# A change to a kernel

A Trainium2 kernel in raw Bass. Each change is traced through the code before it is run; then its result is given, and at the end why.

## The inputs

From the reference program:

~~~python
D_MODEL = 2048
BATCH = 1
SEQ = 512
DEPTH = 1
HEAD_DIM = 128
MIX_WIDTH = D_MODEL
N_RET_HEADS = MIX_WIDTH // HEAD_DIM // 2
N_DIFF_HEADS = MIX_WIDTH // HEAD_DIM // 2
RET_DK = HEAD_DIM
RET_DV = HEAD_DIM
RET_WIDTH = N_RET_HEADS * RET_DV
DIFF_DQK = HEAD_DIM // 2
DIFF_DV = HEAD_DIM
DIFF_WIDTH = N_DIFF_HEADS * DIFF_DV
D_FF = 4 * D_MODEL
RET_CHUNK = 128
Q_BLOCK = 128
ROPE_THETA = 500000.0
RET_THETA = 10000.0
DIFF_ROT_DIM = DIFF_DQK // 4
NORM_EPS = 1e-6
GN_EPS = 1e-5
IN_SPLITS = (RET_WIDTH, RET_WIDTH, RET_WIDTH, RET_WIDTH,
             N_DIFF_HEADS * 2 * DIFF_DQK, N_DIFF_HEADS * 2 * DIFF_DQK, DIFF_WIDTH)
IN_WIDTH = sum(IN_SPLITS)
kernel_name = "hybrid_retention_diffattn_block"
_drawn_inputs = setup_inputs
def setup_inputs(seed: int = 0) -> dict:
    key = jax.random.key(seed)
    ks = jax.random.split(key, 18)
    f32 = jnp.float32
    x = jax.random.normal(ks[0], (BATCH, SEQ, D_MODEL), f32)
    c = jax.random.normal(ks[1], (BATCH, D_MODEL), f32)
    w_ada = jax.random.normal(ks[2], (DEPTH, D_MODEL, 6 * D_MODEL), f32) * (0.5 * D_MODEL ** -0.5)
    b_ada = jax.random.normal(ks[3], (DEPTH, 6 * D_MODEL), f32) * 0.02
    norm1_w = 1.0 + 0.05 * jax.random.normal(ks[4], (DEPTH, D_MODEL), f32)
    norm2_w = 1.0 + 0.05 * jax.random.normal(ks[5], (DEPTH, D_MODEL), f32)
    w_in = jax.random.normal(ks[6], (DEPTH, D_MODEL, IN_WIDTH), f32) * D_MODEL ** -0.5
    ret_gn_w = 1.0 + 0.05 * jax.random.normal(ks[7], (DEPTH, RET_WIDTH), f32)
    diff_lq1 = 0.1 * jax.random.normal(ks[8], (DEPTH, DIFF_DQK), f32)
    diff_lk1 = 0.1 * jax.random.normal(ks[9], (DEPTH, DIFF_DQK), f32)
    diff_lq2 = 0.1 * jax.random.normal(ks[10], (DEPTH, DIFF_DQK), f32)
    diff_lk2 = 0.1 * jax.random.normal(ks[11], (DEPTH, DIFF_DQK), f32)
    diff_subln_w = 1.0 + 0.05 * jax.random.normal(ks[12], (DEPTH, DIFF_WIDTH), f32)
    w_out = jax.random.normal(ks[13], (DEPTH, MIX_WIDTH, D_MODEL), f32) * MIX_WIDTH ** -0.5
    w_mlp1 = jax.random.normal(ks[14], (DEPTH, D_MODEL, D_FF), f32) * D_MODEL ** -0.5
    w_mlp2 = jax.random.normal(ks[15], (DEPTH, D_FF, D_MODEL), f32) * D_FF ** -0.5
    final_norm_w = 1.0 + 0.05 * jax.random.normal(ks[16], (D_MODEL,), f32)
    return {"x": x, "c": c, "w_ada": w_ada, "b_ada": b_ada, "norm1_w": norm1_w,
            "norm2_w": norm2_w, "w_in": w_in, "ret_gn_w": ret_gn_w,
            "diff_lq1": diff_lq1, "diff_lk1": diff_lk1, "diff_lq2": diff_lq2,
            "diff_lk2": diff_lk2, "diff_subln_w": diff_subln_w, "w_out": w_out,
            "w_mlp1": w_mlp1, "w_mlp2": w_mlp2, "final_norm_w": final_norm_w}
def setup_inputs(seed=0):
    import zlib
    import numpy as np
    out = dict(_drawn_inputs(seed))
    spreads = {}
    factors = {'norm1_w': 3.733,
     'ret_gn_w': 8.0,
     'diff_lq1': 5.977,
     'diff_lk1': 64.0,
     'diff_lq2': 64.0,
     'diff_subln_w': 32.2,
     'norm2_w': 8.0,
     'diff_lk2': 8.0}
    for name, (base, spread) in spreads.items():
        noise = np.random.default_rng([zlib.crc32(name.encode()), seed]).standard_normal(out[name].shape)
        drawn = base * np.exp(spread * noise) if base else spread * noise
        out[name] = __import__('jax').numpy.asarray(drawn.astype(out[name].dtype))
    for name, factor in factors.items():
        out[name] = (out[name] * factor).astype(out[name].dtype)
    return out
~~~

## The kernel

This version passes the check below. Parts that the changes do not touch are left out, as marked.

~~~python
from contextlib import ExitStack
import numpy as np
import concourse.bass as bass
from concourse import mybir
F32 = mybir.dt.float32
F32R = mybir.dt.float32r
BF16 = mybir.dt.bfloat16
ALU = mybir.AluOpType
ACT = mybir.ActivationFunctionType
AX_X = mybir.AxisListType.X
P128 = 128
D = 2048
TOK = 512
KT = D // P128
TB = TOK // P128
HD = 128
NRET = 8
NDIF = 8
DQK = HD // 2
FF = 4 * D
HALF = D // 2
# ... lines 22 to 24 left out
QK_SCALE = float(DQK) ** -0.5
SQUARE_TOP = 1.8446e19
MEAN_TOP = 2.658e36
FLOOR = -3.0e38
LN_SCALE = 2.0 ** -64
BLOCKS = 8
# ... lines 31 to 38 stand in the diff
C_DIF = FIRST + 6 * EARLY + 8 * (NRET - 1 - EARLY)
C_OUT = C_DIF + 6 * NDIF
# ... lines 41 to 50 stand in the diff
    return slice(NORM_BLOCKS[n - 1][0], NORM_BLOCKS[n - 1][-1] + 1)
def half_tokens(part):
# ... lines 53 to 62 stand in the diff
COLS_6, COLS_8, COLS_LAST = sum(ADA_6), sum(ADA_8), sum(ADA_LAST)
C_LOOP = EARLY * COLS_6
# ... lines 65 to 73 stand in the diff
STRIPS = 1280
ROWS = [0, 128, 384, 768]
V_B1, V_B, V_N1, V_N2, V_FIN, V_HEAD = 0, 32, 96, 112, 128, 144
N_VEC = 160
class Count:
    def __init__(self, base, *terms):
        self.base, self.terms = base, terms
    def __add__(self, n):
        return Count(self.base + n, *self.terms)
    def value(self, per=1, add=0):
        total = self.base // per + add
        for factor, register in self.terms:
            assert factor % per == 0
            total = (factor // per) * register + total
        return total
    def place(self, ring):
        assert all(factor % ring == 0 for factor, _ in self.terms)
        return self.base % ring
    def above(self, n):
        return bool(self.terms) or self.base >= n
def ada_place(a):
    if not a.above(A_RET):
        return a.base % NADA_1, a.base // NADA_1 + 1
    return a.place(NADA), a.value(NADA, 1 + -(-A_RET // NADA_1) - A_RET // NADA)
def made(s):
    if s.above(FIRST):
        return s.value(1, 1 - len(WHOLE))
    return SPLIT.index(s.base) + 1
def w_place(s):
    return (s + (KT - len(WHOLE))).place(NW) if s.above(FIRST) else SPLIT.index(s.base) % NW
# ... lines 104 to 109 left out
def block_kernel(nc, x_t, c, ada, weights, vecs, lams, rot, decay, ident_in, mask_in, out):
    with ExitStack() as ctx:
        def sb(name, shape, dt=F32):
            return ctx.enter_context(nc.sbuf_tensor(name, shape, dt))
        def sem(name):
            return ctx.enter_context(nc.semaphore(name))
        raw = sb("raw", [P128, NRAW, CHUNK])
        w_hi = sb("w_hi", [P128, NW, CHUNK], F32R)
        w_lo = sb("w_lo", [P128, NW, CHUNK], F32R)
        act_hi = sb("act_hi", [P128, KT, TOK], F32R)
        act_lo_at = ExitStack()
        act_lo = act_lo_at.enter_context(nc.sbuf_tensor("act_lo", [P128, KT, TOK], F32R))
        act_lo_at.close()
        rows_out = sb("rows_out", [P128, TB, D])
        xy = sb("xy", [P128, KT, TOK])
        vec = sb("vec", [P128, N_VEC])
        ones = sb("ones", [P128, P128])
        inv_hd = sb("inv_hd", [P128, P128], F32R)
        ident_r = sb("ident_r", [P128, P128], F32R)
        inv_d = sb("inv_d", [P128, 1])
        ident = ident_r[:].bitcast(F32)
        ln_shift = sb("ln_shift", [P128, 1])
        minus_half = sb("minus_half", [P128, TB])
# ... lines 133 to 142 stand in the diff
        v_mean = sb("v_mean", [P128, TB])
        neg_lam = sb("neg_lam", [P128, 1])
        def in_turn(*groups):
            made = []
            for i, group in enumerate(groups):
                stack = ctx if i == len(groups) - 1 else ExitStack()
                made += [stack.enter_context(nc.sbuf_tensor(name, shape, dt)) for name, shape, dt in group]
# ... lines 150 to 153 left out
        sq, sq_head, ve = in_turn([("sq", pair, F32)], [("sq_head", row, F32), ("ve", row, F32)])
        hf, o_sb, sq_hi = in_turn([("hf", pair, F32)], [("o_sb", row, F32), ("sq_hi", row, F32R)])
        rot_a, rot_b = sb("rot_a", row), sb("rot_b", row)
        ssq, rs0 = in_turn([("ssq", row, F32)], [("rs0", row, F32)])
        r_all, rs1 = in_turn([("r_all", row, F32)], [("rs1", row, F32)])
        sq_lo = sb("sq_lo", row, F32R)
        ssq, rs0, r_all, rs1 = ssq[:], rs0[:], r_all[:], rs1[:]
# ... lines 161 to 171 stand in the diff
        q_hi = sbh("q_hi", [P128, TOK], F32R)
        q_lo = sbh("q_lo", [P128, TOK], F32R)
        k_hi = sbh("k_hi", [P128, TOK], F32R)
        k_lo = sbh("k_lo", [P128, TOK], F32R)
        v_sb = sbh("v_sb", [P128, TOK])
        v_tok = sbh("v_tok", [P128, TB, P128])
        strips = sbh("strips", [P128, STRIPS])
        prob = sbh("prob", [P128, 2, STRIPS])
# ... lines 180 to 187 stand in the diff
        mask = sbh("mask", [P128, TOK], BF16)
        top = sbh("top", [P128, 8])
        ntop = sbh("ntop", [P128, 8])
        total = sbh("total", [P128, 8])
# ... lines 192 to 201 left out
        bank = [ctx.enter_context(nc.psum_tensor(f"bank{i}", [P128, TOK], F32)) for i in range(8)]
        ps_a, ps_b, ps_c, ps_d = bank[4:8]
        c_landed, vec_landed = sem("c_landed"), sem("vec_landed")
        lam_landed, ident_landed, mask_landed = sem("lam_landed"), sem("ident_landed"), sem("mask_landed")
# ... lines 206 to 217 stand in the diff
        spread_done, r_all_ready = sem("spread_done"), sem("r_all_ready")
        hf_ready, h_ready = sem("hf_ready"), sem("h_ready")
        act_hi_ready, act_ready = sem("act_hi_ready"), sem("act_ready")
# ... lines 221 to 246 left out
        def _(sp):
            def load_raw(s):
                r = s.place(NRAW)
                before = s + -NRAW
                if not s.terms and before.base in WHOLE:
                    sp.wait_ge(chunk_done, before.base + 1)
                elif s.above(NRAW):
                    sp.wait_ge(lo_ready, made(before))
                sp.dma_start(raw[:, r], weights[s.value()]).then_inc(raw_landed[r], 16)
            def load_ada(a):
                r = ada_place(a)[0]
# ... lines 258 to 283 stand in the diff
            with sp.Fori(EARLY + 1, NRET) as h:
                load_phase(h, Count(C_DIF - 8 * NRET, (8, h)), ADA_8)
            sp.wait_ge(k_ready, NRET)
            sp.dma_start(rot_sb[:, 0], rot[1, 0]).then_inc(rot_landed, 16)
            sp.dma_start(rot_sb[:, 1], rot[1, 1]).then_inc(rot_landed, 16)
# ... lines 289 to 292 left out
            for s in range(C_OUT, C_MLP):
                if C_OUT + 4 <= s < C_OUT + 12:
                    p = s - C_OUT - 4
                    sp.wait_ge(act_ready, KT + 2 * p + 2)
                    sp.dma_start(xy[:, 2 * p:2 * p + 2], x_t[:, 2 * p:2 * p + 2]).then_inc(x_landed[p], 16)
# ... lines 298 to 305 stand in the diff
            for tb in range(TB):
                if tb < 3:
                    sp.wait_ge(scaled_v, tb + 1)
                else:
                    sp.wait_ge(scaled_s, 1)
                sp.dma_start(out[tb * P128:(tb + 1) * P128, :], rows_out[:, tb]).then_inc(out_written, 16)
            sp.wait_ge(out_written, 16 * TB)
        @block.tensor
        def _(pe):
            def split_products(pairs, s, done=chunk_done):
                w = w_place(s)
                pe.wait_ge(hi_ready, made(s))
                for i, acc, hi, lo, first, _, ready in pairs:
                    if ready is not None:
                        pe.wait_ge(*ready)
                    stationary = w_hi[:, w, i * P128:(i + 1) * P128]
                    pe.matmul(acc, stationary, hi, start=first, stop=False)
                    pe.matmul(acc, stationary, lo, start=False, stop=False)
                pe.wait_ge(lo_ready, made(s))
                for i, acc, hi, _, _, last, _ in pairs:
                    mm = pe.matmul(acc, w_lo[:, w, i * P128:(i + 1) * P128], hi, start=False, stop=last)
                if done is not None:
                    mm.then_inc(done, 1)
            def tile_chunk(s, b, half):
                split_products([(i, bank[b][:], act_hi[:, 8 * half + i], act_lo[:, 8 * half + i],
# ... lines 331 to 338 stand in the diff
                for i in range(BLOCKS):
                    mm = pe.matmul(bank[i][:], raw[:, k % NRAW, i * P128:(i + 1) * P128], xy[:, k],
                                   start=k == 0, stop=k == KT - 1)
                mm.then_inc(chunk_done, 1)
# ... lines 343 to 376 left out
            def token_sums(n):
                pe.wait_ge(ssq_ready, NORM_SQUARES[n - 1])
                for tb in NORM_BLOCKS[n - 1]:
                    mm = pe.matmul(ps_a[:, tb:tb + 1], ssq[:, tb * P128:(tb + 1) * P128], inv_d[:], start=True, stop=True)
                mm.then_inc(mean_done, 1)
# ... lines 382 to 447 left out
            def project(h, s0, slots, stage):
                for j in range(slots):
                    late = j == 0 and stage is ret_stage
                    if j in stage and not late:
# ... lines 452 to 473 stand in the diff
                project(h, Count(C_DIF - 8 * NRET, (8, h)), 8, ret_stage)
            project(NRET, Count(C_DIF), 6, ret_stage)
# ... lines 476 to 553 left out
        def _(act):
            def round_w(s):
                r, w = s.place(NRAW), w_place(s)
                act.wait_ge(raw_landed[r], 16 * s.value(NRAW, 1))
                before = w_before(s)
                if before is not None:
                    act.wait_ge(chunk_done, before)
                nc.scalar.activation(w_hi[:, w], raw[:, r], ACT.Copy).then_inc(hi_ready, 1)
            def spread(n):
                act.wait_ge(spread_done, n)
                cols = norm_tokens(n)
                nc.scalar.activation(r_all[:, cols], ps_b[:, cols], ACT.Copy).then_inc(r_all_ready, 1)
# ... lines 566 to 571 stand in the diff
            def modulated_hi_part(k, part):
                cols = half_tokens(part)
                act.wait_ge(*((hf_half_ready, k + 1) if part == 0 else (hf_ready, KT + k + 1)))
                nc.scalar.activation(act_hi[:, k, cols], hf[:, k % 2, cols], ACT.Identity, bias=modr[:, 1, k:k + 1])\
                    .then_inc(act_hi_half_ready if part == 0 else act_hi_ready, 1)
            def square_part(part):
# ... lines 578 to 593 stand in the diff
                act.wait_ge(chunk_done, s_end.value())
                if not isinstance(h, int) or h > 0:
                    act.wait_ge(v_turned, h)
                nc.scalar.activation(v_sb[:], bank[2][:], ACT.Copy).then_inc(v_ready, 1)
            def round_rotated(n, to):
                act.wait_ge(rotated, n)
                nc.scalar.activation(to[:], rot_a, ACT.Copy).then_inc(rotated_hi, 1)
# ... lines 601 to 651 left out
            def head(h, s0, slots, stage):
                for j in range(slots):
# ... lines 654 to 658 left out
                    if j == 2:
                        round_rotated(2 * h + 1, q_hi)
# ... lines 661 to 698 stand in the diff
                head(h, Count(C_DIF - 8 * NRET, (8, h)), 8, ret_stage)
            head(NRET, Count(C_DIF), 6, ret_stage)
# ... lines 701 to 791 left out
        def _(dve):
            def rest_w(s):
# ... lines 794 to 831 stand in the diff
                dve.wait_ge(act_hi_ready, 2 * KT * n + k + 1)
                nc.vector.scalar_tensor_tensor(act_lo[:, k], hf[:, k % 2], shift, act_hi[:, k].bitcast(F32),
                                               ALU.add, ALU.subtract).then_inc(act_ready, 1)
            def whole_rest(k):
                dve.wait_ge(h_ready, WHOLE.index(k) + 1)
                dve.wait_ge(act_hi_ready, k + 1)
# ... lines 838 to 844 stand in the diff
                nc.vector.scalar_tensor_tensor(hf[:, k % 2, cols], xy[:, k, cols], amul[:, 1, k:k + 1], r_all[:, cols],
                                               ALU.mult, ALU.mult).then_inc(hf_half_ready if part == 0 else hf_ready, 1)
            def modulated_rest_part(k, part):
                cols = half_tokens(part)
                dve.wait_ge(*((act_hi_half_ready, k + 1) if part == 0 else (act_hi_ready, 2 * KT + k + 1)))
# ... lines 850 to 852 left out
            def residual_part(part):
                m, cols = KT - 1, half_tokens(part)
                dve.wait_ge(*((tile_half_done, 1) if part == 0 else (chunk_done, C_MLP)))
                nc.vector.scalar_tensor_tensor(xy[:, m, cols], bank[3 + 4 * part][:, cols], modr[:, 0, m:m + 1], xy[:, m, cols],
                                               ALU.mult, ALU.add).then_inc(bank_free[3] if part == 0 else x_last_ready, 1)
# ... lines 858 to 875 stand in the diff
                    if not is_k:
                        dve.wait_ge(k_ready, h)
                dve.wait_ge(rot_landed, 64 if dif else 32)
# ... lines 879 to 891 left out
            def rotate_q(h, s_end, dif):
                rotate(h, bank[0], s_end, q_read, 0, dif)
            def rotate_k(h, s_end, dif):
                rotate(h, bank[1], s_end, k_read, 1, dif)
# ... lines 896 to 968 left out
            def combine(hp):
                dve.wait_ge(second_ready, hp - NRET + 1)
                for ib in range(TB):
                    cols = slice(ROWS[ib], ROWS[ib] + (ib + 1) * P128)
# ... lines 973 to 975 left out
            def diff_strips(hp):
                dve.wait_ge(diff_turned, hp - NRET + 1)
                for acc, at, n in ((ps_a, STRIP[0], 512), (ps_b, STRIP[1], 384), (ps_c, STRIP[2], 384)):
# ... lines 979 to 995 stand in the diff
                    if j == 1:
                        means_of_v(h - 1)
                    rest_w(s0 + (j + 1))
# ... lines 999 to 1001 left out
                    if j == 2:
                        rotate_q(h, s0 + 2, dif)
                    if j == 4:
# ... lines 1005 to 1017 stand in the diff
                        tops1(h - 1)
                    if j == 1:
# ... lines 1020 to 1035 left out
                    if j == 5:
                        var_eps(h - 1)
            nc.vector.memset(ones[:], 1.0).then_inc(const_ready, 1)
# ... lines 1039 to 1077 stand in the diff
                                                            ALU.mult, ALU.add, lam_sum[:, e:e + 1])
# ... lines 1079 to 1092 stand in the diff
                head_ret(h, Count(C_DIF - 8 * NRET, (8, h)), ADA_8)
            head_ret(NRET, Count(C_DIF), ADA_LAST, dif=True)
            dve.wait_ge(modr_ready, NRET)
            nc.vector.scalar_tensor_tensor(amul[:, 1], modr[:, 2], 1.0, vec[:, V_N2:V_N2 + KT], ALU.add, ALU.mult)\
                .then_inc(scale_ready, 1)
# ... lines 1098 to 1147 left out
            for g in range(1, 4):
                for t in range(4):
# ... lines 1150 to 1152 left out
                    for half in range(2 if (g, t) != (1, 0) else 1):
                        rest_w(Count(C_OUT + 8 * g + 2 * t + half + (1 if (g, t) != (1, 0) else 2)))
                    residual_out(m, Count(C_OUT + 2 * m + 2))
# ... lines 1156 to 1166 stand in the diff
            sum_square_part(0)
            token_mean(2)
            rest_w(Count(C_MLP))
# ... lines 1170 to 1290 left out
    first = [0, NRET, 2 * NRET] + [3 * NRET + h for h in range(EARLY + 1)]
# ... lines 1292 to 1301 left out
    cols = w_ada.T.reshape(6, KT, P128, 2, HALF).transpose(0, 1, 3, 2, 4)
    first = np.stack([cols[1], cols[0]], axis=1).reshape(-1, P128, HALF)
# ... lines 1304 to 1338 left out
    rows = np.arange(P128)
# ... lines 1340 to 1359 left out
~~~

## The check

Each version is built for the chip and then run in the instruction-level simulator with its race detector on. The run must end, and the outputs must be finite and agree with the reference within bounds. A version can fail by a data race, a semaphore race, a deadlock, NaN or inf, wrong values, a read of memory that it has not written, or a refusal by the build. The simulator fills memory that was never written with NaN and refuses most reads of bytes that still belong to an earlier tile.

## Change 1, to the kernel above

~~~diff
--- before.py
+++ after.py
@@ -31,8 +31,8 @@
 CHUNK = BLOCKS * P128
 NRAW = 4
 NW = 2
-NADA = 4
-NADA_1 = 6
+NADA = 2
+NADA_1 = 3
 MLP_GROUPS = FF // P128 // BLOCKS
 EARLY = 4
 FIRST = KT
@@ -41,10 +41,12 @@
 C_MLP = C_OUT + 2 * KT
 PER_GROUP = 4 * BLOCKS
 N_CHUNKS = C_MLP + PER_GROUP * MLP_GROUPS
-A_RET = 4 * KT
-N_ADA = 12 * KT
+A_RET = 2 * KT
 NORM_BLOCKS = ((0, 1, 2, 3), (0, 1), (2, 3), (0, 1, 2, 3))
-NORM_SQUARES = (KT, 2 * KT, 2 * KT + 1, 3 * KT + 1)
+PE_SQUARES = (1, 4, 7, 10, 13)
+DVE_SQUARES = tuple(m for m in range(KT) if m not in PE_SQUARES)
+FIRST_SUMS = len(DVE_SQUARES) - 1
+NORM_SQUARES = tuple(FIRST_SUMS + n for n in (0, KT, KT + 1, 2 * KT + 1))
 def norm_tokens(n):
     return slice(NORM_BLOCKS[n - 1][0] * P128, (NORM_BLOCKS[n - 1][-1] + 1) * P128)
 def norm_columns(n):
@@ -53,10 +55,12 @@
     return slice(part * TOK // 2, (part + 1) * TOK // 2)
 def squares(m):
     return m + (1 if m >= 2 * KT else 0)
+def square_sums(m):
+    return squares(m) - KT + FIRST_SUMS
 def ada_phase(h):
     if not isinstance(h, int):
-        return Count(A_RET + 2 * (C_LOOP - COLS_8 * (EARLY + 1)), (2 * COLS_8, h))
-    return Count(A_RET + 2 * (COLS_6 * (h - 1) if h <= EARLY else C_LAST))
+        return Count(A_RET + C_LOOP - COLS_8 * (EARLY + 1), (COLS_8, h))
+    return Count(A_RET + (COLS_6 * (h - 1) if h <= EARLY else C_LAST))
 ADA_6 = (0, 1, 1, 2, 0, 1)
 ADA_8 = (1,) * 8
 ADA_LAST = (0, 1, 1, 2, 0, 0)
@@ -65,9 +69,7 @@
 C_LAST = C_LOOP + (NRET - 1 - EARLY) * COLS_8
 C_GATE2 = C_LAST + COLS_LAST
 assert C_GATE2 == 3 * KT
-K_GROUPS = ((0,),) + tuple((k, k + 1) for k in range(1, KT - 1, 2)) + ((KT - 1,),)
-GROUP_OF = {k: g for g, ks in enumerate(K_GROUPS) for k in ks}
-WHOLE = tuple(range(1, KT, 2))
+WHOLE = tuple(range(1, KT - 1, 2))
 SPLIT = tuple(k for k in range(KT) if k not in WHOLE)
 Y_SPLITS = ((2, 3, 4), (5, 6, 7), (8, 9), (10, 11, 12), (13, 14), (), (15,))
 STRIP = [0, 512, 896, 1152]
@@ -133,10 +135,8 @@
         mod1 = sb("mod1", [P128, KT, 2])
         modr = sb("modr", [P128, 4, KT])
         amul = sb("amul", [P128, 2, KT])
-        part1 = sb("part1", [P128, KT, 2, 2])
-        sum1 = sb("sum1", [P128, 2, 2])
-        partr = sb("partr", [P128, 8, 2])
-        sumr = sb("sumr", [P128, 8])
+        part1 = sb("part1", [P128, 2])
+        partr = sb("partr", [P128, 8])
         tok_v = sb("tok_v", [P128, TB])
         tok_r = sb("tok_r", [P128, TB])
         v_sum = sb("v_sum", [P128, TB])
@@ -161,11 +161,11 @@
         sq_head, ve, o_sb, sq_hi, sq_lo = sq_head[:], ve[:], o_sb[:], sq_hi[:], sq_lo[:]
         rot_a, rot_b = rot_a[:], rot_b[:]
         def square_at(m):
-            return hf[:, m % 2] if m < KT and m % 4 >= 2 else sq[:, m % 2]
+            return rows_out[:, m // 4, m % 4 * TOK:(m % 4 + 1) * TOK] if m < KT else sq[:, m % 2]
         heads = ExitStack()
         def sbh(name, shape, dt=F32):
             return heads.enter_context(nc.sbuf_tensor(name, shape, dt))
-        ada_sb = sbh("ada_sb", [P128, NADA, HALF])
+        ada_sb = sbh("ada_sb", [P128, NADA, D])
         silu_c = sbh("silu_c", [P128, D])
         rot_sb = sbh("rot_sb", [P128, 2, TOK])
         decay_sb = sbh("decay_sb", [P128, TOK])
@@ -180,8 +180,8 @@
         def ada_at(r):
             if r < NADA:
                 return ada_sb[:, r]
-            return prob[:].rearrange("p a b -> p (a b)")[:, (r - NADA) * HALF:(r - NADA + 1) * HALF]
-        early = prob[:].rearrange("p a b -> p (a b)")[:, (NADA_1 - NADA) * HALF:]
+            return prob[:].rearrange("p a b -> p (a b)")[:, (r - NADA) * D:(r - NADA + 1) * D]
+        early = prob[:].rearrange("p a b -> p (a b)")[:, (NADA_1 - NADA) * D:]
         lam_in = early[:, 0:4 * DQK].rearrange("p (a b) -> p a b", a=4)
         lam_prod = early[:, 4 * DQK:6 * DQK].rearrange("p (a b) -> p a b", a=2)
         mask_f = early[:, 6 * DQK:6 * DQK + P128]
@@ -206,12 +206,14 @@
         rot_landed, decay_landed = sem("rot_landed"), sem("decay_landed")
         raw_landed = [sem(f"raw_landed{i}") for i in range(NRAW)]
         ada_landed = [sem(f"ada_landed{i}") for i in range(NADA_1)]
+        half_landed = [sem(f"half_landed{i}") for i in range(4)]
         x_landed = [sem(f"x_landed{i}") for i in range(KT // 2)]
         hi_ready, lo_ready, chunk_done = sem("hi_ready"), sem("lo_ready"), sem("chunk_done")
         const_ready, setup_ready = sem("const_ready"), sem("setup_ready")
-        silu_ready, dot_done = sem("silu_ready"), sem("dot_done")
-        mod_summed, mod_ready, scale_ready = sem("mod_summed"), sem("mod_ready"), sem("scale_ready")
-        modr_summed, modr_ready = sem("modr_summed"), sem("modr_ready")
+        c_spread, silu_ready = sem("c_spread"), sem("silu_ready")
+        half_dotted, dot_done = sem("half_dotted"), sem("dot_done")
+        scale_ready, modr_ready = sem("scale_ready"), sem("modr_ready")
+        first_done = sem("first_done")
         lam_dotted, lam_exped, lam_ready = sem("lam_dotted"), sem("lam_exped"), sem("lam_ready")
         sq_ready, ssq_ready = sem("sq_ready"), sem("ssq_ready")
         mean_done, tok_v_ready, tok_r_ready = sem("mean_done"), sem("tok_v_ready"), sem("tok_r_ready")
@@ -258,26 +260,38 @@
                 ring = NADA if a.above(A_RET) else NADA_1
                 if a.above(ring):
                     sp.wait_ge(dot_done, a.value(1, 1 - ring))
-                sp.dma_start(ada_at(r), ada[a.value()]).then_inc(ada_landed[r], 16)
+                rows = ada.rearrange("(r h) p d -> r p h d", h=2)[a.value()]
+                sp.dma_start(ada_at(r).rearrange("p (h d) -> p h d", h=2), rows).then_inc(ada_landed[r], 16)
+            def load_ada_half(i):
+                to = ada_at(i // 2)[:, i % 2 * HALF:(i % 2 + 1) * HALF]
+                sp.dma_start(to, ada[i]).then_inc(half_landed[i], 16)
             def load_phase(h, s0, slots):
                 part = 0
                 for j in range(len(slots)):
                     load_raw(s0 + (j + 2))
-                    for _ in range(2 * slots[j]):
+                    for _ in range(slots[j]):
                         load_ada(ada_phase(h) + part)
                         part += 1
                     if j == 2 and (not isinstance(h, int) or h < NRET):
                         sp.wait_ge(strips_ready, h)
                         sp.dma_start(decay_sb[:], decay[h]).then_inc(decay_landed, 16)
-            sp.dma_start(silu_c[:], c.partition_broadcast(P128)).then_inc(c_landed, 16)
             for p in range(KT // 2):
                 sp.dma_start(xy[:, 2 * p:2 * p + 2], x_t[:, 2 * p:2 * p + 2]).then_inc(x_landed[p], 16)
             for k in range(KT):
-                for a in range(4 * k, 4 * k + 4):
-                    load_ada(Count(a))
-                    if a % 4 == 2:
-                        load_raw(Count(k))
+                if k == 0:
+                    for i in range(4):
+                        load_ada_half(i)
+                else:
+                    for e in range(2):
+                        load_ada(Count(2 * k + e))
+                load_raw(Count(k))
+                if k == 1:
+                    sp.dma_start(lam_in, lams.partition_broadcast(P128)).then_inc(lam_landed, 16)
+                    sp.dma_start(mask_f, mask_in).then_inc(mask_landed, 16)
             load_raw(Count(FIRST))
+            sp.dma_start(rot_sb[:, 0], rot[0, 0]).then_inc(rot_landed, 16)
+            sp.dma_start(rot_sb[:, 1], rot[0, 1]).then_inc(rot_landed, 16)
+            sp.dma_start(decay_sb[:], decay[0]).then_inc(decay_landed, 16)
             load_raw(Count(FIRST + 1))
             for h in range(1, EARLY + 1):
                 load_phase(h, Count(FIRST + 6 * (h - 1)), ADA_6)
@@ -298,8 +312,8 @@
                 load_raw(Count(s))
                 m = (s - C_OUT - 4) // 2
                 if s % 2 == C_OUT % 2 and 4 <= m < 12:
-                    for a in range(4):
-                        load_ada(Count(A_RET + 2 * C_GATE2 + 4 * (m - 4) + a))
+                    for a in range(2):
+                        load_ada(Count(A_RET + C_GATE2 + 2 * (m - 4) + a))
             with sp.Fori(0, (N_CHUNKS - C_MLP) // 4) as i:
                 for j in range(4):
                     load_raw(Count(C_MLP + j, (4, i)))
@@ -331,8 +345,42 @@
                                  half == 0 and i == 0, half == 1 and i == BLOCKS - 1, None)
                                 for i in range(BLOCKS)], s)
             def first_chunk(k):
-                split_products([(i, bank[i][:], act_hi[:, k], act_lo[:, k], k == 0, k == KT - 1,
-                                 (act_ready, SPLIT.index(k) + 1) if i == 0 else None) for i in range(BLOCKS)], Count(k))
+                w = w_place(Count(k))
+                def product(i, weight, moving, start=False, stop=False):
+                    return pe.matmul(bank[i][:], weight[:, w, i * P128:(i + 1) * P128], moving[:, k], start=start, stop=stop)
+                pe.wait_ge(hi_ready, made(Count(k)))
+                pe.wait_ge(act_hi_ready, k + 1)
+                for i in range(BLOCKS):
+                    product(i, w_hi, act_hi, start=k == 0)
+                pe.wait_ge(act_ready, SPLIT.index(k) + 1)
+                if k < KT - 1:
+                    for i in range(BLOCKS):
+                        product(i, w_hi, act_lo)
+                    pe.wait_ge(lo_ready, made(Count(k)))
+                    for i in range(BLOCKS):
+                        mm = product(i, w_lo, act_hi)
+                    mm.then_inc(chunk_done, 1)
+                else:
+                    pe.wait_ge(lo_ready, made(Count(k)))
+                    for i in range(BLOCKS):
+                        product(i, w_hi, act_lo)
+                        product(i, w_lo, act_hi, stop=True).then_inc(*((first_done, 1) if i < BLOCKS - 1 else (chunk_done, 1)))
+            def spread_c():
+                pe.wait_ge(c_landed, 16)
+                for i in range(4):
+                    pe.matmul(bank[i][:], ones[0:1], silu_c[0:1, i * TOK:(i + 1) * TOK], start=True, stop=True)\
+                        .then_inc(c_spread, 1)
+            def first_sums():
+                for n, m in enumerate(PE_SQUARES + (None,)):
+                    if m is None:
+                        pe.wait_ge(ssq_ready, FIRST_SUMS)
+                    else:
+                        pe.wait_ge(sq_ready, m + 1)
+                    for tb in range(TB):
+                        tokens = slice(tb * P128, (tb + 1) * P128)
+                        mm = pe.matmul(ps_a[:, tb:tb + 1], ssq[:, tokens] if m is None else square_at(m)[:, tokens], inv_d[:],
+                                       start=n == 0 and tb == 0, stop=m is None, skip_group_check=True)
+                mm.then_inc(mean_done, 1)
             def whole_chunk(k):
                 pe.wait_ge(raw_landed[k % NRAW], 16 * (k // NRAW + 1))
                 pe.wait_ge(h_ready, WHOLE.index(k) + 1)
@@ -452,22 +500,26 @@
                         stage[j](h - 1)
                     if j % 2 == 0:
                         pe.wait_ge((q_read, k_read, v_ready, gate_ready)[j // 2], h)
+                    if isinstance(h, int) and h == 1 and j == 1:
+                        pe.wait_ge(act_ready, KT)
                     tile_chunk(s0 + j, j // 2, j % 2)
                     if late:
                         if isinstance(h, int) and h == 1:
                             pe.wait_ge(gate_ready, 1 + EARLY)
                         stage[j](h - 1)
             pe.wait_ge(const_ready, 4)
-            token_sums(1)
+            spread_c()
+            first_sums()
             token_spread(1)
-            pe.wait_ge(r_all_ready, 1)
+            pe.wait_ge(silu_ready, 4)
             for k in range(KT):
                 if k in WHOLE:
                     whole_chunk(k)
                 else:
                     first_chunk(k)
             pe.wait_ge(setup_ready, 2)
-            pe.wait_ge(act_ready, KT)
+            pe.wait_ge(act_ready, len(SPLIT) + sum(k < KT // 2 for k in WHOLE))
+            pe.wait_ge(r_all_ready, 1)
             for h in range(1, EARLY + 1):
                 project(h, Count(FIRST + 6 * (h - 1)), 6, ret_stage)
             with pe.Fori(EARLY + 1, NRET) as h:
@@ -566,6 +618,8 @@
             def modulated_hi(n, k):
                 act.wait_ge(hf_ready, KT * n + k + 1)
                 shift = mod1[:, k, 1:2] if n == 0 else modr[:, 1, k:k + 1]
+                if n == 0:
+                    act.wait_ge(dot_done, 2 * k + 2)
                 if n == 0 and k in WHOLE:
                     nc.scalar.activation(xy[:, k], hf[:, k % 2], ACT.Identity, bias=shift).then_inc(h_ready, 1)
                 nc.scalar.activation(act_hi[:, k], hf[:, k % 2], ACT.Identity, bias=shift).then_inc(act_hi_ready, 1)
@@ -578,16 +632,15 @@
                 m = 2 * KT - 1
                 cols = half_tokens(part)
                 act.wait_ge(*((bank_free[3], 4) if part == 0 else (x_last_ready, 1)))
-                act.wait_ge(ssq_ready, m - 1)
+                act.wait_ge(ssq_ready, square_sums(m) - 1)
                 nc.scalar.activation(sq[:, m % 2, cols], xy[:, KT - 1, cols], ACT.Square).then_inc(sq_ready, 1)
             def square_x(m, x_wait):
                 act.wait_ge(*x_wait)
-                ring = 4 if m < KT else 2
-                if m % KT >= ring:
-                    act.wait_ge(ssq_ready, squares(m) - ring + 1)
+                if m >= KT and m % KT >= 2:
+                    act.wait_ge(ssq_ready, square_sums(m) - 1)
                 nc.scalar.activation(square_at(m), xy[:, m % KT], ACT.Square).then_inc(sq_ready, 1)
-            def take_gate(h, source, s_end):
-                act.wait_ge(chunk_done, s_end.value())
+            def take_gate(h, source, done, count):
+                act.wait_ge(done, count)
                 to = xy[:, NRET + h] if isinstance(h, int) else xy[:, bass.ds(h + NRET, 1)].squeeze(1)
                 nc.scalar.activation(to, source[:], ACT.Silu).then_inc(gate_ready, 1)
             def take_v(h, s_end):
@@ -661,38 +714,33 @@
                     if j == 4:
                         round_rotated(2 * h + 2, k_hi)
                 if slots == 8:
-                    take_gate(h, bank[3], s0 + 8)
+                    take_gate(h, bank[3], chunk_done, (s0 + 8).value())
+            act.dma_start(silu_c[0:1], c.partition_broadcast(1)).then_inc(c_landed, 16)
             act.dma_start(vec[:], vecs).then_inc(vec_landed, 16)
             act.dma_start(v_tok[:, 0], ident_in).then_inc(ident_landed, 16)
-            act.dma_start(lam_in, lams.partition_broadcast(P128)).then_inc(lam_landed, 16)
-            act.dma_start(mask_f, mask_in).then_inc(mask_landed, 16)
-            act.wait_ge(c_landed, 16)
-            nc.scalar.activation(silu_c[:], silu_c[:], ACT.Silu).then_inc(silu_ready, 1)
             for m in range(KT):
                 square_x(m, (x_landed[m // 2], 16))
-            act.dma_start(rot_sb[:, 0], rot[0, 0]).then_inc(rot_landed, 16)
-            act.dma_start(rot_sb[:, 1], rot[0, 1]).then_inc(rot_landed, 16)
-            act.dma_start(decay_sb[:], decay[0]).then_inc(decay_landed, 16)
-            if 0 in SPLIT:
-                round_w(Count(0))
-            spread(1)
-            for g, ks in enumerate(K_GROUPS):
-                for k in ks:
-                    modulated_hi(0, k)
-                for k in K_GROUPS[g + 1] if g + 1 < len(K_GROUPS) else ():
-                    if k in SPLIT:
-                        round_w(Count(k))
-                if g == 5:
+                if m % 2 == 1 and m < 8:
+                    i = m // 2
+                    act.wait_ge(c_spread, i + 1)
+                    nc.scalar.activation(silu_c[:, i * TOK:(i + 1) * TOK], bank[i][:], ACT.Silu).then_inc(silu_ready, 1)
+            round_w(Count(0))
+            for k in range(KT):
+                modulated_hi(0, k)
+                if k == 0:
+                    spread(1)
+                if k + 1 in SPLIT:
+                    round_w(Count(k + 1))
+                if k == 9:
                     act.wait_ge(lam_dotted, 1)
                     nc.scalar.activation(lam_exp[:], lam_sum[:], ACT.Exp).then_inc(lam_exped, 1)
             round_w(Count(FIRST))
             round_rotated(1, q_hi)
+            round_rotated(2, k_hi)
             act.wait_ge(act_ready, KT)
-            for h in range(2):
-                take_gate(h, bank[3 + h], Count(FIRST))
-            round_rotated(2, k_hi)
-            for h in range(2, EARLY + 1):
-                take_gate(h, bank[3 + h], Count(FIRST))
+            for h in range(EARLY):
+                take_gate(h, bank[3 + h], first_done, 4 + h)
+            take_gate(EARLY, bank[3 + EARLY], chunk_done, FIRST)
             for h in range(1, EARLY + 1):
                 head(h, Count(FIRST + 6 * (h - 1)), 6, ret_stage)
             with act.Fori(EARLY + 1, NRET) as h:
@@ -794,38 +842,42 @@
                 r, w = s.place(NRAW), w_place(s)
                 dve.wait_ge(hi_ready, made(s))
                 nc.vector.tensor_tensor(w_lo[:, w], raw[:, r], w_hi[:, w].bitcast(F32), ALU.subtract).then_inc(lo_ready, 1)
-            def dot_ada(a, to):
+            def dot_ada(a, to, start=0.0):
                 r, landed = ada_place(a)
                 dve.wait_ge(ada_landed[r], 16 * landed)
-                half = a.base % 2
-                nc.vector.tensor_tensor_reduce(ada_at(r), ada_at(r), silu_c[:, half * HALF:(half + 1) * HALF],
-                                               1.0, 0.0, ALU.mult, ALU.add, to).then_inc(dot_done, 1)
-            def dots1(k, e):
-                dot_ada(Count(4 * k + e), part1[:, k, e // 2, e % 2:e % 2 + 1])
-            def modulation1(g):
-                ks = slice(K_GROUPS[g][0], K_GROUPS[g][-1] + 1)
-                n = len(K_GROUPS[g])
-                dve.wait_ge(dot_done, 4 * ks.stop)
-                nc.vector.tensor_tensor(sum1[:, 0:n], part1[:, ks, :, 0], part1[:, ks, :, 1], ALU.add).then_inc(mod_summed, 1)
-                dve.wait_ge(mod_summed, g + 1)
-                bias = vec[:, V_B1 + 2 * ks.start:V_B1 + 2 * ks.stop].rearrange("p (a b) -> p a b", b=2)
-                nc.vector.tensor_tensor(mod1[:, ks], sum1[:, 0:n], bias, ALU.add).then_inc(mod_ready, 1)
-                dve.wait_ge(mod_ready, g + 1)
-                nc.vector.scalar_tensor_tensor(amul[:, 0, ks], mod1[:, ks, 0], 1.0,
-                                               vec[:, V_N1 + ks.start:V_N1 + ks.stop], ALU.add, ALU.mult)\
-                    .then_inc(scale_ready, 1)
+                nc.vector.tensor_tensor_reduce(ada_at(r), ada_at(r), silu_c[:], 1.0, start, ALU.mult, ALU.add, to)\
+                    .then_inc(dot_done, 1)
+            def dot1(k, e):
+                col = V_B1 + 2 * k + e
+                dot_ada(Count(2 * k + e), mod1[:, k, e:e + 1], vec[:, col:col + 1])
+            def half_dot(e, half):
+                dve.wait_ge(half_landed[2 * e + half], 16)
+                cols = slice(half * HALF, (half + 1) * HALF)
+                if half:
+                    dve.wait_ge(half_dotted, e + 1)
+                start, to = (part1[:, e:e + 1], mod1[:, 0, e:e + 1]) if half else (vec[:, V_B1 + e:V_B1 + e + 1], part1[:, e:e + 1])
+                nc.vector.tensor_tensor_reduce(ada_at(e)[:, cols], ada_at(e)[:, cols], silu_c[:, cols], 1.0, start,
+                                               ALU.mult, ALU.add, to).then_inc(dot_done if half else half_dotted, 1)
+            def scale1(k):
+                dve.wait_ge(dot_done, 2 * k + 1)
+                nc.vector.scalar_tensor_tensor(amul[:, 0, k:k + 1], mod1[:, k, 0:1], 1.0, vec[:, V_N1 + k:V_N1 + k + 1],
+                                               ALU.add, ALU.mult).then_inc(scale_ready, 1)
             def token_mean(n):
                 dve.wait_ge(mean_done, n)
                 cols = norm_columns(n)
                 nc.vector.tensor_scalar(tok_v[:, cols], ps_a[:, cols], NORM_EPS, None, ALU.add).then_inc(tok_v_ready, 1)
             def normed(n, k):
-                dve.wait_ge(scale_ready, GROUP_OF[k] + 1 if n == 0 else len(K_GROUPS) + 1)
-                dve.wait_ge(r_all_ready, 3 if n else 1)
-                if k >= 2 and n == 0 and k in WHOLE:
+                dve.wait_ge(scale_ready, k + 1 if n == 0 else KT + 1)
+                if n == 0 and k == 0:
+                    dve.wait_ge(spread_done, 1)
+                else:
+                    dve.wait_ge(r_all_ready, 3 if n else 1)
+                if k >= 2 and n == 0 and k - 2 in WHOLE:
                     dve.wait_ge(act_hi_ready, k - 1)
                 elif k >= 2:
                     dve.wait_ge(act_ready, 2 * KT + k - 1 if n else SPLIT.index(k - 2) + 1)
-                nc.vector.scalar_tensor_tensor(hf[:, k % 2], xy[:, k], amul[:, n, k:k + 1], r_all, ALU.mult, ALU.mult)\
+                roots = ps_b[:] if n == 0 and k == 0 else r_all
+                nc.vector.scalar_tensor_tensor(hf[:, k % 2], xy[:, k], amul[:, n, k:k + 1], roots, ALU.mult, ALU.mult)\
                     .then_inc(hf_ready, 1)
             def modulated_rest(n, k):
                 shift = mod1[:, k, 1:2] if n == 0 else modr[:, 1, k:k + 1]
@@ -838,7 +890,7 @@
                 nc.vector.tensor_tensor(act_lo[:, k], xy[:, k], act_hi[:, k].bitcast(F32), ALU.subtract).then_inc(act_ready, 1)
             def normed_part(k, part):
                 cols = half_tokens(part)
-                dve.wait_ge(scale_ready, len(K_GROUPS) + 1)
+                dve.wait_ge(scale_ready, KT + 1)
                 dve.wait_ge(r_all_ready, 2 + part)
                 if k >= 2:
                     dve.wait_ge(*((act_half_ready, k - 1) if part == 0 else (act_ready, 2 * KT + k - 1)))
@@ -858,18 +910,29 @@
             def sum_square_part(part):
                 m, cols = 2 * KT - 1, half_tokens(part)
                 dve.wait_ge(sq_ready, m + 1 + part)
-                dve.wait_ge(ssq_ready, m)
+                dve.wait_ge(ssq_ready, square_sums(m) + part)
                 nc.vector.tensor_tensor(ssq[:, cols], ssq[:, cols], sq[:, m % 2, cols], ALU.add).then_inc(ssq_ready, 1)
             def sum_square(m):
                 dve.wait_ge(sq_ready, squares(m) + 1)
                 if m % KT:
-                    dve.wait_ge(ssq_ready, squares(m))
+                    dve.wait_ge(ssq_ready, square_sums(m))
                     nc.vector.tensor_tensor(ssq, ssq, square_at(m), ALU.add).then_inc(ssq_ready, 1)
                 else:
                     nc.vector.tensor_copy(ssq, square_at(m)).then_inc(ssq_ready, 1)
+            def first_square_sums():
+                dve.wait_ge(sq_ready, DVE_SQUARES[1] + 1)
+                nc.vector.tensor_tensor(ssq, square_at(DVE_SQUARES[0]), square_at(DVE_SQUARES[1]), ALU.add)\
+                    .then_inc(ssq_ready, 1)
+                for n, m in enumerate(DVE_SQUARES[2:]):
+                    dve.wait_ge(sq_ready, m + 1)
+                    dve.wait_ge(ssq_ready, n + 1)
+                    nc.vector.tensor_tensor(ssq, ssq, square_at(m), ALU.add).then_inc(ssq_ready, 1)
             def rotate(h, src, s_end, read, is_k, dif):
                 n = 2 * h + is_k
-                dve.wait_ge(chunk_done, s_end.value())
+                if isinstance(h, int) and h == 0:
+                    dve.wait_ge(first_done, is_k + 1)
+                else:
+                    dve.wait_ge(chunk_done, s_end.value())
                 if is_k:
                     dve.wait_ge(q_ready, h + 1)
                 if not isinstance(h, int) or h > 0:
@@ -979,17 +1042,13 @@
                     op = nc.vector.tensor_copy(strips[:, at:at + n], acc[:, 0:n])
                 op.then_inc(strips_ready, 1)
             def modulation_rest(a, part):
-                for e in range(2):
-                    dot_ada(a + e, partr[:, part, e:e + 1])
-            def modulation_sum(n, col, width, dots):
+                dot_ada(a, partr[:, part:part + 1])
+            def modulation_sum(col, width, dots):
                 dve.wait_ge(dot_done, dots)
-                nc.vector.tensor_tensor(sumr[:, 0:width], partr[:, 0:width, 0], partr[:, 0:width, 1], ALU.add)\
-                    .then_inc(modr_summed, 1)
-                dve.wait_ge(modr_summed, n)
                 flat = modr[:].rearrange("p a b -> p (a b)")
                 to = flat[:, bass.ds(col, width)] if not isinstance(col, int) else flat[:, col:col + width]
                 bias = vec[:, bass.ds(col + V_B, width)] if not isinstance(col, int) else vec[:, V_B + col:V_B + col + width]
-                nc.vector.tensor_tensor(to, sumr[:, 0:width], bias, ALU.add).then_inc(modr_ready, 1)
+                nc.vector.tensor_tensor(to, partr[:, 0:width], bias, ALU.add).then_inc(modr_ready, 1)
             def head_ret(h, s0, slots, dif=False):
                 part = 0
                 for j in range(len(slots)):
@@ -1005,13 +1064,13 @@
                         var_eps(h - 1)
                         rotate_k(h, s0 + 4, dif)
                     for _ in range(slots[j]):
-                        modulation_rest(ada_phase(h) + 2 * part, part)
+                        modulation_rest(ada_phase(h) + part, part)
                         part += 1
                     if j == 0:
                         decay_strips(h - 1)
-                first, end = ada_phase(h), ada_phase(h) + 2 * sum(slots)
-                col = COLS_8 * h + (C_LOOP - COLS_8 * (EARLY + 1)) if not isinstance(h, int) else (first.base - A_RET) // 2
-                modulation_sum(h, col, sum(slots), end.value())
+                first, end = ada_phase(h), ada_phase(h) + sum(slots)
+                col = COLS_8 * h + (C_LOOP - COLS_8 * (EARLY + 1)) if not isinstance(h, int) else first.base - A_RET
+                modulation_sum(col, sum(slots), end.value())
             def head_dif(h, s0):
                 for j in range(6):
                     if j == 0:
@@ -1039,39 +1098,36 @@
             nc.vector.memset(inv_d[:], 1.0 / D).then_inc(const_ready, 1)
             dve.wait_ge(const_ready, 1)
             nc.vector.tensor_scalar(inv_hd[:], ones[:], 1.0 / HD, None, ALU.mult).then_inc(const_ready, 1)
-            for m in range(KT):
-                sum_square(m)
             dve.wait_ge(ident_landed, 16)
             nc.vector.tensor_copy(ident_r[:], v_tok[:, 0]).then_inc(const_ready, 1)
+            first_square_sums()
             dve.wait_ge(vec_landed, 16)
-            dve.wait_ge(silu_ready, 1)
-            dots1(0, 0)
+            dve.wait_ge(silu_ready, 4)
+            half_dot(0, 0)
+            half_dot(0, 1)
+            scale1(0)
             token_mean(1)
-            dots1(0, 1)
-            dots1(0, 2)
-            dots1(0, 3)
-            modulation1(0)
-            for g, ks in enumerate(K_GROUPS):
-                dots = [(k, e) for k in (K_GROUPS[g + 1] if g + 1 < len(K_GROUPS) else ()) for e in range(4)]
-                for k in ks:
-                    normed(0, k)
-                for k, e in dots[:2]:
-                    dots1(k, e)
-                for k in ks:
-                    if k in SPLIT:
-                        modulated_rest(0, k)
-                for k in ks:
-                    if k in SPLIT:
-                        rest_w(Count(k))
-                for k, e in dots[2:]:
-                    dots1(k, e)
-                if dots:
-                    modulation1(g + 1)
-                if g == 1:
+            dve.wait_ge(tok_r_ready, 1)
+            half_dot(1, 0)
+            half_dot(1, 1)
+            for k in range(KT):
+                normed(0, k)
+                if k == 0:
+                    rest_w(Count(0))
+                    modulated_rest(0, 0)
+                if k + 1 < KT:
+                    dot1(k + 1, 0)
+                if k in SPLIT and k > 0:
+                    rest_w(Count(k))
+                    modulated_rest(0, k)
+                if k + 1 < KT:
+                    dot1(k + 1, 1)
+                    scale1(k + 1)
+                if k == 2:
                     dve.wait_ge(mask_landed, 16)
                     nc.vector.memset(mask[:, 0:TOK - P128], 0.0)
                     nc.vector.tensor_copy(mask[:, TOK - P128:], mask_f).then_inc(setup_ready, 1)
-                if g == 4:
+                if k == 7:
                     dve.wait_ge(lam_landed, 16)
                     for e in range(2):
                         op = nc.vector.tensor_tensor_reduce(lam_prod[:, e], lam_in[:, 2 * e], lam_in[:, 2 * e + 1], 1.0, 0.0,
@@ -1079,14 +1135,18 @@
                     op.then_inc(lam_dotted, 1)
                     dif_w = vec[:, V_HEAD + NRET:V_HEAD + NRET + NDIF]
                     nc.vector.tensor_scalar(dif_w, dif_w, 1.0 - LAM_INIT, None, ALU.mult).then_inc(setup_ready, 1)
+            for k in WHOLE:
+                if k < KT // 2:
+                    whole_rest(k)
             rest_w(Count(FIRST))
+            rotate_q(0, Count(FIRST), False)
+            rotate_k(0, Count(FIRST), False)
+            for k in WHOLE:
+                if k >= KT // 2:
+                    whole_rest(k)
             dve.wait_ge(lam_exped, 1)
             nc.vector.tensor_scalar(neg_lam[:], lam_exp[:, 1:2], lam_exp[:, 0:1], LAM_INIT, ALU.subtract, ALU.subtract)\
                 .then_inc(lam_ready, 1)
-            for k in WHOLE:
-                whole_rest(k)
-            rotate_q(0, Count(FIRST), False)
-            rotate_k(0, Count(FIRST), False)
             for h in range(1, EARLY + 1):
                 head_ret(h, Count(FIRST + 6 * (h - 1)), ADA_6)
             with dve.Fori(EARLY + 1, NRET) as h:
@@ -1156,11 +1216,11 @@
                     sum_square(KT + m)
                     if m in (8, 12):
                         n = m // 4 - 2
-                        modulation_sum(NRET + 1 + n, C_GATE2 + 8 * n, 8, A_RET + 2 * C_GATE2 + 16 * (n + 1))
+                        modulation_sum(C_GATE2 + 8 * n, 8, A_RET + C_GATE2 + 8 * (n + 1))
                     if m < 12:
                         for e in range(2):
                             col = 2 * (m - 4) + e
-                            modulation_rest(Count(A_RET + 2 * (C_GATE2 + col)), col % 8)
+                            modulation_rest(Count(A_RET + C_GATE2 + col), col % 8)
             rest_w(Count(C_MLP - 1))
             dve.wait_ge(x_landed[KT // 2 - 1], 32)
             residual_part(0)
~~~

### Trace

1. The hunks in order.
- Constants: `NADA` 4→2, `NADA_1` 6→3, `A_RET` 64→32; `PE_SQUARES`, `DVE_SQUARES`, `FIRST_SUMS`; `ada_phase` halves; `K_GROUPS` removed; `WHOLE` ends at 13.
- SBUF: `part1`, `partr` shrink, `sum1`, `sumr` go; squares of `m < KT` move to `rows_out`; `ada_sb` rows are D wide.
- Semaphores: `half_landed[4]`, `c_spread`, `half_dotted`, `first_done` added; sum semaphores removed.
- SP: `load_ada` loads D-wide rows; `load_ada_half` serves k = 0; setup loads move to SP.
- PE: `first_chunk` reordered; `spread_c` in banks 0-3; `first_sums` in `ps_a`.
- ACT: silu by quarters, `spread(1)` after `modulated_hi(0, 0)`, gates on `first_done`.
- DVE: one dot per column with bias as start, `half_dot`, `scale1`, `first_square_sums`, new order of the first loop.
- Tail: `modulation_sum` and `modulation_rest` arguments halved.

2. Space and overlap. `ada_sb` is 2·2048·4 = 16384 bytes, as 4·1024·4 was. `prob` has 2560 floats; slot 2 takes 0..2047 and `early` starts at (3−2)·2048 = 2048 with 256 + 128 + 128 = 512 floats, ending at 2560. The layout fits and nothing grows.

3. Spread of c. Does anything read `silu_c` unwritten? The DMA fills row 0 and PE waits `c_landed` 16. Four matmuls take `ones[0:1]` and 512 columns each, one bank each, fp32. `const_ready` 4 covers `ones`, `inv_d`, `inv_hd` and `ident_r`. ACT rewrites quarter i only after `c_spread` ≥ i+1, and later matmuls read other quarters. Reuse of banks 0-3 by `first_chunk` stands behind `pe.wait_ge(silu_ready, 4)`. Closed.

4. First sums. `DVE_SQUARES` has 11 members, so `FIRST_SUMS` = 10. `first_square_sums` increments once, then nine times: 10. PE takes squares 1, 4, 7, 10, 13 after `sq_ready` ≥ m+1. In `ps_a` only the first matmul (n = 0, tb = 0) has `start`. The Trainium skill's PSUM page says that clears the bits of the whole bank in the written quadrants and later matmuls overwrite where the bit is clear, so columns 1-3 begin afresh and then accumulate. Correct sums.

5. `rows_out` shares bytes with `act_lo`, since `act_lo_at.close()` precedes it. Is a square overwritten before it is read? `act_lo[:, 0]` is written by `modulated_rest(0, 0)`, after `normed(0, 0)`, which waits `spread_done` 1. That follows the mean, which PE issues after `ssq_ready` 10 and its own reads, with `mean_done` on the last in-order matmul. All squares are consumed by then.

6. `ps_b`. Do DVE and ACT touch it at once? DVE reads it in `normed(0, 0)`. ACT's `spread(1)` comes after `modulated_hi(0, 0)`, which waits `hf_ready` 1, the increment of that very DVE read. Ordered. `normed(0, 1)` then uses `r_all` after `r_all_ready` 1.

7. Half dots. SP issues `load_ada_half(0..3)`: i = 0, 1 fill slot 0; i = 2, 3 fill slot 1, each with `.then_inc(half_landed[i], 16)`. `half_dot(0, 0)` waits `half_landed[0]` 16 and writes `part1[:, 0:1]`, raising `half_dotted` to 1. `half_dot(0, 1)` waits for 1, writes `mod1[:, 0, 0:1]` and makes `dot_done` 1. `scale1(0)` waits for 1. `half_dot(1, 0)` and `(1, 1)` bring `dot_done` to 2. `vec_landed` covers the start values. Good so far; note that `ada_landed[0]` and `ada_landed[1]` are both still 0.

8. Full rows at k = 1. SP calls `load_ada(Count(2))`: `ada_place` gives 2 % 3 = 2; `a.above(3)` is false; `ada_landed[2]` becomes 16. `load_ada(Count(3))`: slot 0, wait `dot_done` ≥ 3 + 1 − 3 = 1, met by row 0's second half. Its completion makes `ada_landed[0]` equal 16. This is the first increment that semaphore receives.

9. Consumers. Does the place function know that rows 0 and 1 skipped `ada_landed`? `ada_place` is unchanged: `return a.base % NADA_1, a.base // NADA_1 + 1`.
- DVE at k = 0: `normed(0, 0)`, `rest_w(Count(0))`, `modulated_rest(0, 0)`, then `dot1(1, 0)`, a = 2: slot 2, landed 0 + 1 = 1, wait 16. Met; `dot_done` 3.
- `dot1(1, 1)`, a = 3: slot 0, landed 3 // 3 + 1 = 2, so `dve.wait_ge(ada_landed[r], 16 * landed)` waits `ada_landed[0]` ≥ 32. The value is 16.

10. Can another load raise it to 32? The next row in slot 0 is a = 6. SP reaches it after a = 4 (`dot_done` ≥ 2, met) and a = 5 (`dot_done` ≥ 3, met). For a = 6 it waits `dot_done` ≥ 6 + 1 − 3 = 4. The fourth increment of `dot_done` is the dot of a = 3 itself, which waits for 32. DVE waits for SP and SP for DVE: a cycle that no timing avoids.

11. Could an omitted line increment `ada_landed[0]`? The base used the same formula with every row loaded by `load_ada`: a = 0 waited for 16 and a = 6 for 32 in slot 0. That count was exact with one increment per load. The left-out lines are untouched, and the complete `load_ada` and `load_ada_half` are printed. Neither adds to `ada_landed[0]` for row 0.

12. The offset for later rows has the same assumption: a = 32 waits for 12 fills of slot 0 (1 + 11 − 16 + 16), counting row 0, while `ada_landed` would have seen 11 including its own. The miscount is therefore uniform in slots 0 and 1, not compensated anywhere.

13. Other engines at that point. `scale1(1)` comes behind the stuck `dot1(1, 1)`, so `scale_ready` stays 1 and `normed(0, 1)` does not run. ACT stops in `modulated_hi(0, 1)` at `hf_ready` 2. PE finishes chunk 0 (`act_ready` 1, `lo_ready` 1), then stops at `whole_chunk(1)` on `h_ready` 1. Every engine halts.

14. Something earlier? `raw` slots 0 and 1 land normally. The wait `tok_r_ready` 1 on DVE comes after `token_mean(1)`; its producer is in left-out lines, so only its place after `tok_v` can be checked. The new operands are fp32 in SBUF or matmul outputs in PSUM. No race or illegal operand was found before `dot1(1, 1)`.

15. Forecast. The deciding fault is the fill count of slot 0: row 0 signals `half_landed` while `ada_place` still counts it in `ada_landed`. The wait for 32 at row 3 meets a value of 16 on every schedule, and the only load that could lift it waits for that dot. The version is expected to hang in the first modulation loop.

Verdict before the run: it deadlocks (chance of passing: 4 in 100).

### Result

The version failed with a data race.

~~~text
PsumBankConflict: PSUM bank conflict (core 0): PE WRITE(bank5) and the earlier Activation READ(bank5) both use PSUM bank 5, partitions 0-31, and nothing orders them: the earlier instruction is Activation instruction #26 and engine PE is only synchronized with Activation instructions through #25.
Prior Instruction I-5641 : ACT Activation wait:S[spread_done]>=1 out=[dt.float32@r_all_set:[[512, 128], [1, 512]]] in=[dt.float32@bank5_set:[[512, 128], [1, 512]], 0, 1, 0] func=ActivationFunctionType.Copy  update:S[r_all_ready]++1
Current Instruction I-710 :  PE Matmult out=[dt.float32@bank5_set:[[512, 128], [1, 512]]] in=[dt.float32r@act_hi_set:[[8192, 128], [1, 512]], dt.float32r@w_hi_set+640:[[2048, 128], [1, 128]]] start_tensor_calc=True stop_tensor_calc=False tile_size=(128, 128) tile_position=(0, 0) 
~~~

## Trying a fix

The message sets PE's `bank5` write (`act_hi`, `w_hi_set+640`, so `i` = 5 of `first_chunk(0)`) against ACT instruction #26, the `bank5` read in `spread(1)`. PE is synchronized through #25. The change put `spread(1)` behind `modulated_hi(0, 0)`, whose `act_hi_ready` admits PE, and moved `pe.wait_ge(r_all_ready, 1)` behind the chunk loop. `bank[5]` is `ps_b`; step 6 ordered only DVE and ACT. PE must wait for `r_all_ready` 1 before that product; waiting there leaves banks 0-4 free to begin. Behind it stands step 9's hang: row 3 wants 32 in `ada_landed[0]`, which holds 16. Signalling each row's second half on `ada_landed` mends every later count, including those of slot 1 and the rows from `A_RET` on.

~~~diff
--- before.py
+++ after.py
@@ -207,5 +207,5 @@
         raw_landed = [sem(f"raw_landed{i}") for i in range(NRAW)]
         ada_landed = [sem(f"ada_landed{i}") for i in range(NADA_1)]
-        half_landed = [sem(f"half_landed{i}") for i in range(4)]
+        half_landed = [sem(f"half_landed{i}") for i in range(2)]
         x_landed = [sem(f"x_landed{i}") for i in range(KT // 2)]
         hi_ready, lo_ready, chunk_done = sem("hi_ready"), sem("lo_ready"), sem("chunk_done")
@@ -265,5 +265,5 @@
             def load_ada_half(i):
                 to = ada_at(i // 2)[:, i % 2 * HALF:(i % 2 + 1) * HALF]
-                sp.dma_start(to, ada[i]).then_inc(half_landed[i], 16)
+                sp.dma_start(to, ada[i]).then_inc(ada_landed[i // 2] if i % 2 else half_landed[i // 2], 16)
             def load_phase(h, s0, slots):
                 part = 0
@@ -352,4 +352,6 @@
                 pe.wait_ge(act_hi_ready, k + 1)
                 for i in range(BLOCKS):
+                    if k == 0 and i == 5:
+                        pe.wait_ge(r_all_ready, 1)
                     product(i, w_hi, act_hi, start=k == 0)
                 pe.wait_ge(act_ready, SPLIT.index(k) + 1)
@@ -520,5 +522,4 @@
             pe.wait_ge(setup_ready, 2)
             pe.wait_ge(act_ready, len(SPLIT) + sum(k < KT // 2 for k in WHOLE))
-            pe.wait_ge(r_all_ready, 1)
             for h in range(1, EARLY + 1):
                 project(h, Count(FIRST + 6 * (h - 1)), 6, ret_stage)
@@ -852,5 +853,5 @@
                 dot_ada(Count(2 * k + e), mod1[:, k, e:e + 1], vec[:, col:col + 1])
             def half_dot(e, half):
-                dve.wait_ge(half_landed[2 * e + half], 16)
+                dve.wait_ge(ada_landed[e] if half else half_landed[e], 16)
                 cols = slice(half * HALF, (half + 1) * HALF)
                 if half:
~~~

`r_all_ready` 1 follows ACT's `bank5` read and needs nothing from chunk 0, so the wait orders the write without a cycle. With the second halves counted, `ada_landed[0]` reaches 32 at row 3; that load follows `dot_done` 1, hence the wait for 16. The sums for later rows then match. Remaining risk lies in code the run never reached, notably `w_before` under the new `WHOLE` and the left-out rotations. A pass is more likely than not. Chance of passing: 77 in 100.

The patched version failed with a data race.

~~~text
RaceCondition: Single-core race (core 0)
WRITE(partr) without proper synchronization with prior op READ(partr) which is DVE instruction #300, but this WRITE is only synchronized with DVE instructions through #299.
Prior Instruction I-7646 : DVE TensorTensor wait:S[dot_done]>=52 out=[dt.float32@modr_set+15:[[64, 128], [1, 5]]] in=[dt.float32@partr_set:[[8, 128], [1, 5]], dt.float32@vec_set+47:[[160, 128], [1, 5]]] op=AluOpType.add  update:S[modr_ready]++1
Current Instruction I-7665 : DVE TENSOR_TENSOR_REDUCE wait:S[ada_landed0]>=R[DVE_tmp_7662] out=[dt.float32@ada_sb_set:[[4096, 128], [1, 2048]], dt.float32@partr_set:[[8, 128], [1, 1]]] in=[dt.float32@ada_sb_set:[[4096, 128], [1, 2048]], dt.float32@silu_c_set:[[2048, 128], [1, 2048]], 0, 1] isa_opcode=174 verify=True op_name=TENSOR_TENSOR_REDUCE rd1_en=True subdim=0 shape=CustomDveShape.TTSS imm2=0.0 row=1 perf_max=0 stateful=False 
~~~

### A second try, on top of the first

The first faults are gone: the run is past the chunk loop into the looped heads, and a fault they hid shows. DVE instruction #300 is `modulation_sum` of head 4: `dot_done` 32 + 20 = 52, `modr_set+15`, five columns of `partr`. The next dot, the first of `ADA_8`, writes `partr[:, 0:1]` at `j == 0`, synchronized only through #299. Formerly `dve.wait_ge(modr_summed, n)` followed the reader of `partr`; the change removed it with `sumr`. The 0 in front of `ADA_6` lets other waits come between in the early heads. A wait for `modr_ready` must follow each sum whose columns are written again: `h` after head `h`, and `NRET + 1 + n` in the tail, where the sum at `m` = 8 stands directly before new dots.

~~~diff
--- before.py
+++ after.py
@@ -1073,4 +1073,5 @@
                 col = COLS_8 * h + (C_LOOP - COLS_8 * (EARLY + 1)) if not isinstance(h, int) else first.base - A_RET
                 modulation_sum(col, sum(slots), end.value())
+                dve.wait_ge(modr_ready, h)
             def head_dif(h, s0):
                 for j in range(6):
@@ -1219,4 +1220,5 @@
                         n = m // 4 - 2
                         modulation_sum(C_GATE2 + 8 * n, 8, A_RET + C_GATE2 + 8 * (n + 1))
+                        dve.wait_ge(modr_ready, NRET + 1 + n)
                     if m < 12:
                         for e in range(2):
~~~

Each `head_ret` adds one to `modr_ready`, so `h` is exact after head `h`; the tail sums make it 9 and 10. The waits are for earlier DVE instructions, so no cycle arises, and every later dot is ordered after the read of `partr`. No memory is added. What remains is the later code, still unreached: the differential heads, the sums of squares from `KT` on and the tail, whose printed counts agree. A pass is likely. Chance of passing: 80 in 100.

The patched version passed the check.

The runs confirm that both races are gone and the dots run past row 3; no run tested the count change alone, and the patched version was not run on a chip. The patch cures the faults, with slightly more order than needed: the wait after the sum at `m` = 12 guards no new dot. "whose columns are written again" does not hold there, since `m < 12` ends the dots. Nor did a new wait have to follow every sum whose columns are written again: the run of the first try got past the dots behind the sums of heads 1 to 3, and `dve.wait_ge(modr_ready, NRET)` already stood behind head `NRET`. Which other waits cover the early heads cannot be read in full here, since part of that code is left out.

## Why change 1 failed

The rule for the first race: `act_hi_ready` 1 tells PE only that ACT has finished `modulated_hi(0, 0)`, not the next ACT instruction. Before the change the wait for `r_all_ready` stood before the k loop and protected the read of `ps_b`.

The Trainium skill's PSUM page says that a TensorE write and a ScalarE read of one bank and quadrant at once raise `PSUM_COLLISION` and mostly give the reader wrong data. A matmul that lands before the read also replaces the roots. A chip could be harmed on schedules where the two meet; that is not run.

The rule for the second: even within DVE the check asks for an order by waits, direct or through other engines, or by an explicit drain, between a read and a later overwrite. Whether a chip's DVE would break this order was not run. A wait for `dot_done` orders the sum after the dots that made its columns, but not the next dots after the sum. The intermediate sum's own semaphore had given that second order.

The trace in hindsight. Step 6 stopped short. Its order of the DVE read before the ACT read is true, but it closed at "Ordered" without counting the next writer, PE. Step 3 had checked the reuse of banks 0-3 by `first_chunk`, yet no step did so for bank 5. Step 13 even let PE finish chunk 0 before the hang, which puts its write to bank 5 ahead of the cycle. Step 14's "No race" was therefore false. Step 15 and the verdict were wrong to name the fill count as the deciding fault, since the race comes before the hang. `range(BLOCKS)` with eight banks and the diff's moved wait showed it.

The hang of steps 8 to 12 holds by the printed arithmetic, but no run showed it by itself. In the patched version rows 0 and 1 count again: row 3 brings `ada_landed[0]` to 32, and row 32 makes the twelfth fill that step 12 names.

Step 1 noted that `sum1` and `sumr` go and that the sum semaphores are removed. No step asked which reuse of `partr` those waits had protected, so the second race went unseen.

To carry over. When a change moves a wait, removes one with its buffer, or reorders a read behind the instruction whose semaphore another engine uses, list every later writer of the bytes or bank by number and alias, the same engine included, and find the wait that covers the read itself.
